# A change to a kernel

A Trainium2 kernel in Tile. Each change is traced through the code before it is run; then its result is given, and at the end why.

## The inputs

From the reference program:

~~~python
D_MODEL = 1024
BATCH = 1
SEQ = 128
DEPTH = 2
DEC_BATCH = 1
DEC_SEQ = 256
PAST_LEN = 128
GRID_W = 64
N_MIXERS = 2
N_ATTN_LAYERS = (DEPTH + 1) // 2
N_GMLP_LAYERS = DEPTH // 2
N_HEADS = 16
HEAD_DIM = D_MODEL // N_HEADS
NA_ROWS = 8
NA_COLS = 16
Q_BLOCK = 128
CHUNK = 128
GMLP_WIDTH = 2 * D_MODEL
GMLP_GROUPS = 16
GMLP_GROUP_DIM = GMLP_WIDTH // GMLP_GROUPS
FFN_DIM = 2816
CONV_W = 3
EPS = 1e-6
kernel_name = 'hybrid_natten_gmlp_diffusion_step'
_drawn_inputs = setup_inputs
def setup_inputs(seed: int = 0) -> dict:
    key = jax.random.key(seed)
    ks = jax.random.split(key, 24)
    D, E, F, G = D_MODEL, GMLP_WIDTH, FFN_DIM, GMLP_GROUPS
    nrm = jax.random.normal
    return {
        'x_prompt': nrm(ks[0], (BATCH, SEQ, D), jnp.float32),
        'x_sample': nrm(ks[1], (DEC_BATCH, DEC_SEQ, D), jnp.float32),
        'cache_k': nrm(ks[2], (DEC_BATCH, N_ATTN_LAYERS, N_HEADS, PAST_LEN, HEAD_DIM), jnp.float32),
        'cache_v': nrm(ks[3], (DEC_BATCH, N_ATTN_LAYERS, N_HEADS, PAST_LEN, HEAD_DIM), jnp.float32),
        'c': nrm(ks[4], (DEC_BATCH, D), jnp.float32),
        'c_ctx': nrm(ks[5], (D,), jnp.float32),
        'w_ada': nrm(ks[6], (DEPTH, D, 6 * D), jnp.float32) * D ** -0.5,
        'b_ada': nrm(ks[7], (DEPTH, 6 * D), jnp.float32) * 0.01,
        'norm_mix_g': 1.0 + 0.02 * nrm(ks[8], (DEPTH, D), jnp.float32),
        'norm_ffn_g': 1.0 + 0.02 * nrm(ks[9], (DEPTH, D), jnp.float32),
        'norm_final_g': 1.0 + 0.02 * nrm(ks[10], (D,), jnp.float32),
        'w_qkv': nrm(ks[11], (N_ATTN_LAYERS, D, 3 * D), jnp.float32) * D ** -0.5,
        'w_attn_out': nrm(ks[12], (N_ATTN_LAYERS, D, D), jnp.float32) * D ** -0.5,
        'rpb': 0.2 * nrm(ks[13], (N_ATTN_LAYERS, N_HEADS, 2 * NA_ROWS - 1, 2 * NA_COLS - 1), jnp.float32),
        'w_gmlp_in': nrm(ks[14], (N_GMLP_LAYERS, D, 2 * E), jnp.float32) * D ** -0.5,
        'g_gmlp_v': 1.0 + 0.02 * nrm(ks[15], (N_GMLP_LAYERS, E), jnp.float32),
        'w_spatial': nrm(ks[16], (N_GMLP_LAYERS, G, CHUNK, CHUNK), jnp.float32) * CHUNK ** -0.5,
        'b_spatial': 1.0 + 0.01 * nrm(ks[17], (N_GMLP_LAYERS, G, CHUNK), jnp.float32),
        'w_gmlp_out': nrm(ks[18], (N_GMLP_LAYERS, E, D), jnp.float32) * E ** -0.5,
        'w_ffn_up': nrm(ks[19], (DEPTH, D, 2 * F), jnp.float32) * D ** -0.5,
        'w_ffn_conv': nrm(ks[20], (DEPTH, CONV_W, 2 * F), jnp.float32) * CONV_W ** -0.5,
        'b_ffn_conv': 0.01 * nrm(ks[21], (DEPTH, 2 * F), jnp.float32),
        'w_ffn_down': nrm(ks[22], (DEPTH, F, D), jnp.float32) * F ** -0.5,
    }
def setup_inputs(seed=0):
    import zlib
    import numpy as np
    out = dict(_drawn_inputs(seed))
    spreads = {}
    factors = {'norm_mix_g': 3.261,
     'norm_ffn_g': 2.982,
     'norm_final_g': 24.02,
     'rpb': 22.872,
     'g_gmlp_v': 186.898,
     'b_spatial': 200.0,
     'b_ffn_conv': 7.213,
     'cache_k': 8.0,
     'cache_v': 8.0}
    for name, (base, spread) in spreads.items():
        noise = np.random.default_rng([zlib.crc32(name.encode()), seed]).standard_normal(out[name].shape)
        drawn = base * np.exp(spread * noise) if base else spread * noise
        out[name] = __import__('jax').numpy.asarray(drawn.astype(out[name].dtype))
    for name, factor in factors.items():
        out[name] = (out[name] * factor).astype(out[name].dtype)
    return out
~~~

## The kernel

This version passes the check below. Parts that the changes do not touch are left out, as marked.

~~~python
from contextlib import ExitStack
import concourse.bass as bass
import concourse.tile as tile
from concourse import mybir
from concourse.masks import make_identity
from concourse._compat import with_exitstack
F32 = mybir.dt.float32
F32R = mybir.dt.float32r
BF16 = mybir.dt.bfloat16
AF = mybir.ActivationFunctionType
ALU = mybir.AluOpType
AX = mybir.AxisListType
P = 128
D = 1024
KD = D // P
NPR = 128
NSA = 256
NT = NPR + NSA
GROUPS = ((0, 0, NPR), (1, NPR, NT))
HD = 64
NPAIR = 8
E2 = 2048
NG = 16
FF = 2816
KF = FF // P
EPS = 1e-6
FAR = 1e30
SM, CM, GM, SF, CF, GF = range(6)
O_MIXG, O_FFNG, O_FIN, O_GV, O_CW, O_CB = 0, 16, 32, 40, 56, 320
NPRM = 408
ADA_BUFS = 4
@with_exitstack
def backbone(ctx: ExitStack, tc: tile.TileContext, xT_in, cond_in, condr_in, b_ada_in, prm_in,
             ckT_in, cv_in, wsT_in, bs_in, rpb_in, w_ada, w_ada0, w_adaT, w_qk, w_v, w_o, w_gu, w_gv,
             w_gout, w_up, w_down, y_out, skT_out, sv_out):
    nc = tc.nc
    PSUM = bass.MemoryType.PSUM
    cst = ctx.enter_context(tc.tile_pool(name="cst", bufs=1))
    stg = ctx.enter_context(tc.tile_pool(name="stg", bufs=3))
    whp = ctx.enter_context(tc.tile_pool(name="whp", bufs=5))
    wlp = ctx.enter_context(tc.tile_pool(name="wlp", bufs=5))
    adp = ctx.enter_context(tc.tile_pool(name="adp", bufs=ADA_BUFS))
    hp = ctx.enter_context(tc.tile_pool(name="hp", bufs=1))
    tmp = ctx.enter_context(tc.tile_pool(name="tmp", bufs=1))
    ps_mm = ctx.enter_context(tc.tile_pool(name="ps_mm", bufs=3, space=PSUM))
    ps_sc = ctx.enter_context(tc.tile_pool(name="ps_sc", bufs=2, space=PSUM))
    ps_ta = ctx.enter_context(tc.tile_pool(name="ps_ta", bufs=1, space=PSUM))
    ps_tb = ctx.enter_context(tc.tile_pool(name="ps_tb", bufs=1, space=PSUM))
    ps_ad = ctx.enter_context(tc.tile_pool(name="ps_ad", bufs=1, space=PSUM))
    def bank(pool):
        return pool.tile([P, 512], F32, name="bank", tag="bank")
    written = tc.manual_schedule(engines={mybir.EngineType.PE, mybir.EngineType.Activation,
                                          mybir.EngineType.DVE, mybir.EngineType.SP})
    written.__enter__()
    x = [cst.tile([P, NT], F32, name=f"x{k}") for k in range(KD)]
    for k in range(KD):
        (nc.sync, nc.scalar)[k % 2].dma_start(x[k], xT_in[:, k, :])
    cond = cst.tile([P, KD, 2], F32, name="cond")
    nc.gpsimd.dma_start(cond, cond_in)
    b_ada = cst.tile([P, 2, 48], F32, name="b_ada")
    nc.gpsimd.dma_start(b_ada, b_ada_in)
    prm = cst.tile([P, NPRM], F32, name="prm")
    nc.gpsimd.dma_start(prm, prm_in)
    zero = cst.tile([P, 1], F32, name="zero")
    nc.vector.memset(zero, 0.0)
    nc.scalar.activation(zero, zero, AF.Silu)
    fill = cst.tile([P, 512], BF16, name="fill")
    nc.vector.memset(fill, 1.0)
    cond_s = cst.tile([P, KD, 32], F32, name="cond_s")
    nc.vector.memset(cond_s, 0.0)
    ident = cst.tile([P, P], F32, name="ident")
    make_identity(nc, ident)
    ones = cst.tile([P, P], F32, name="ones")
    nc.vector.memset(ones, 1.0)
    mhalf = cst.tile([P, 4], F32, name="mhalf")
    nc.vector.memset(mhalf, -0.5)
    def col(o):
        return prm[:, o:o + 1]
    def load(src, ahead=0):
        a, b = src.shape[1], src.shape[2]
        n = a * b
        st = stg.tile([P, 1024], F32, name="st", tag="st")
        hi = whp.tile([P, 1024], F32R, name="hi", tag="hi")
        nc.sync.dma_start(st[:, :n].rearrange("p (a b) -> p a b", b=b), src)
        lo = wlp.tile([P, 1024], F32R, name="lo", tag="lo")
        with tc.high_priority(ahead):
            nc.scalar.copy(hi[:, :n], st[:, :n])
            nc.vector.tensor_tensor(lo[:, :n], st[:, :n], hi[:, :n].bitcast(F32), ALU.subtract)
        return (hi[:, :n].rearrange("p (a b) -> p a b", b=b),
                lo[:, :n].rearrange("p (a b) -> p a b", b=b))
    def mac(out, a, b, start, stop):
        nc.tensor.matmul(out, a[0], b[0], start=start, stop=False)
        nc.tensor.matmul(out, a[0], b[1], start=False, stop=False)
        nc.tensor.matmul(out, a[1], b[0], start=False, stop=stop)
    def split(hi, lo, src):
        nc.scalar.copy(hi, src)
        nc.vector.tensor_tensor(lo, src, hi.bitcast(F32), ALU.subtract)
    mods = [cst.tile([P, 6, KD, 2], F32, name=f"mod{l}") for l in range(2)]
    def gain(l, pc, ks):
        g = (O_MIXG if pc == CM else O_FFNG) + 8 * l
        n = ks.stop - ks.start
        nc.vector.scalar_tensor_tensor(
            mods[l][:, pc, ks], mods[l][:, pc, ks], 1.0,
            prm[:, g + ks.start:g + ks.stop].unsqueeze(2).to_broadcast([P, n, 2]),
            ALU.add, ALU.mult)
    def ada_load(f):
        w = []
        for hf in range(2):
            st = adp.tile([P, D], F32, name="adw", tag="adw")
            w.append(st.rearrange("p (a b) -> p a b", b=256))
            nc.sync.dma_start(w[hf], w_ada0[f, hf])
        return w
    def ada_products(w):
        pa = bank(ps_ad)
        for kk in range(4):
            for hf in range(2):
                for q in range(2):
                    j = 2 * hf + q
                    nc.tensor.matmul(pa[32 * j:32 * j + 32, 0:P], cond_s[:, 4 * hf + kk, :],
                                     w[hf][:, kk, P * q:P * q + P], start=(kk == 0),
                                     stop=(kk == 3), tile_position=(0, 32 * j))
        sb = tmp.tile([P, 256], F32, name="ada_sb", tag="ada_sb")
        nc.scalar.copy(sb[:, :P], pa[:, :P])
        return sb
    def ada_turned(f, sb, tpool):
        tp = bank(tpool)
        nc.tensor.transpose(tp[:, :P], sb[:, :P], ident)
        t = tp[:, :P].rearrange("p (h q r) -> p h q r", h=2, r=32)
        m = mods[0][:, 0:2, f]
        nc.vector.tensor_tensor(m, t[:, 0, :, 0:2],
                                b_ada[:, 0, 0:16].rearrange("p (q k) -> p q k", q=2)[:, :, f]
                                .unsqueeze(2).to_broadcast([P, 2, 2]), ALU.add)
        nc.vector.tensor_tensor(m, m, t[:, 1, :, 0:2], ALU.add)
        gain(0, CM, slice(f, f + 1))
    class Ada:
        def __init__(self):
            order = [(0, GM), (0, SF), (0, CF)]
            self.todo = [(l, pc, k) for l, pc in order for k in range(KD)]
            self.ready = []
            self.pa = self.done = None
        def load(self, n):
            for _ in range(n):
                if len(self.ready) == ADA_BUFS or not self.todo:
                    return
                l, pc, k = self.todo.pop(0)
                t = adp.tile([P, D], F32, name="adw", tag="adw")
                nc.sync.dma_start(t, w_ada[k * P:(k + 1) * P, (pc - GM) * D:(pc - GM + 1) * D])
                self.ready.append((l, pc, k, t))
        def run(self, n):
            for _ in range(n):
                if not self.ready:
                    self.load(1)
                self.one(*self.ready.pop(0))
        def one(self, l, pc, k, t):
            self.flush()
            if k == 0:
                self.pa = bank(ps_ad)
            for j in range(4):
                nc.tensor.matmul(self.pa[32 * j:32 * j + 32, 0:256], cond_s[:, k, :],
                                 t[:, 256 * j:256 * j + 256], start=(k == 0),
                                 stop=(k == KD - 1), tile_position=(0, 32 * j))
            if k == KD - 1:
                sb = tmp.tile([P, 256], F32, name="ada_sb", tag="ada_sb")
                nc.scalar.copy(sb, self.pa[:, 0:256])
                self.done = (l, pc, sb)
# ... lines 166 to 182 left out
    class AdaV:
        def __init__(self):
            self.cs = self.junk = None
            def both(l, p, q):
                return [(l, pc, k) for k in range(KD) for pc in (p, q)]
            def one(l, p):
                return [(l, p, k) for k in range(KD)]
            self.todo = (both(1, SM, CM)[:8]
                         + [t for k in range(KD) for t in ((0, GF, k), both(1, SM, CM)[8 + k])]
                         + one(1, GM) + both(1, SF, CF) + one(1, GF))
        def start(self, pool):
            self.cs = [pool.tile([P, D], F32, name=f"cs{c}") for c in range(2)]
            self.junk = pool.tile([P, D], BF16, name="junk")
            for c in range(2):
                nc.sync.dma_start(self.cs[c], condr_in[c:c + 1, :].partition_broadcast(P))
                nc.scalar.activation(self.cs[c], self.cs[c], AF.Silu)
        def run(self, n):
            for _ in range(n):
                l, pc, k = self.todo.pop(0)
                t = adp.tile([P, D], F32, name="adw", tag="adw")
                nc.sync.dma_start(t, w_adaT[l, pc, k])
                m = mods[l][:, pc, k]
                for c in range(2):
                    tc.keep_in_program_order(nc.vector.tensor_tensor_reduce(
                        self.junk, t, self.cs[c], 1.0, 0.0, ALU.mult, ALU.add, m[:, c:c + 1]))
                nc.vector.tensor_scalar(m, m, b_ada[:, l, pc * 8 + k:pc * 8 + k + 1], None, ALU.add)
                if pc in (CM, CF):
                    gain(l, pc, slice(k, k + 1))
    ada_v = AdaV()
    def mod(l, pc, k, c):
        return mods[l][:, pc, k, c:c + 1]
    sq = {}
    def square(k, tag="t384"):
        if k == 0:
            sq["acc"] = tmp.tile([P, NT], F32, name="sqacc", tag="sqacc")
            nc.scalar.activation(sq["acc"], x[k], AF.Square)
            return
        t = tmp.tile([P, NT], F32, name="t384", tag=tag, bufs=2 if tag == "t384" else 1)
        nc.scalar.activation(t, x[k], AF.Square)
        if k < KD - 1:
            nc.vector.tensor_tensor(sq["acc"], sq["acc"], t, ALU.add)
        else:
            sq["last"] = t
    def sums(pin=False, between=None):
        ss = bank(ps_tb)
        for i, src in enumerate((sq["acc"], sq["last"])):
            if i and between is not None:
                between()
            for b in range(3):
                mm = nc.tensor.matmul(ss[:, 2 * b:2 * b + 2], src[:, b * P:(b + 1) * P], ones[:, 0:2],
                                 start=(i == 0 and b == 0), stop=(i == 1 and b == 2))
                if pin:
                    tc.keep_in_program_order(mm)
        return ss
    def inverse(ss):
        v = tmp.tile([P, 4], F32, name="rv", tag="rv", bufs=2)
        return rsqrt(ss[:, 0:6].rearrange("p (b c) -> p b c", c=2)[:, :, 0], v[:, 0:3], 1.0 / D)
    def rms():
        return spread(inverse(sums()))
    def spread(r):
        R = bank(ps_tb)
        for b in range(3):
            mm = nc.tensor.matmul(R[:, b * P:(b + 1) * P], r[:, b:b + 1].to_broadcast([P, P]), ident,
                                  start=True, stop=True)
        return R
    def rsqrt(src, v, scale):
        n = v.shape[1]
        nc.vector.tensor_scalar(v, src, scale, EPS, ALU.mult, ALU.add)
        y = tmp.tile([P, 4], F32, name="ry", tag="ry", bufs=2)[:, :n]
        nc.gpsimd.tensor_tensor(y, v, mhalf[:, :n], ALU.pow)
        t = tmp.tile([P, 4], F32, name="rt", tag="rt", bufs=2)[:, :n]
        nc.vector.tensor_tensor(t, y, y, ALU.mult)
        nc.vector.scalar_tensor_tensor(t, t, -0.5, v, ALU.mult, ALU.mult)
        r = tmp.tile([P, 4], F32, name="rr", tag="rr", bufs=2)[:, :n]
        nc.vector.scalar_tensor_tensor(r, t, 1.5, y, ALU.add, ALU.mult)
        return r
    hhi = hp.tile([P, KD, NT + 2], F32R, name="hhi")
    hlo = hp.tile([P, KD, NT + 2], F32R, name="hlo")
    def modulated(l, shift, scale, k, R):
        u = tmp.tile([P, NT], F32, name="t384", tag="t384", bufs=2)
        for c, a, b in GROUPS:
            nc.vector.scalar_tensor_tensor(u[:, a:b], x[k][:, a:b], mod(l, scale, k, c),
                                           R[:, a:b], ALU.mult, ALU.mult)
            nc.scalar.activation(hhi[:, k, a:b], u[:, a:b], AF.Identity,
                                 bias=mod(l, shift, k, c))
            nc.vector.scalar_tensor_tensor(hlo[:, k, a:b], u[:, a:b], mod(l, shift, k, c),
                                           hhi[:, k, a:b].bitcast(F32),
                                           ALU.add, ALU.subtract)
    def early(nxt, k):
        l, shift, scale = nxt
        split(hhi[:, k, NT:], hlo[:, k, NT:], mods[l][:, shift, k])
        for c, a, b in GROUPS:
            g = mod(l, scale, k, c)
            nc.scalar.activation(hhi[:, k, a:b], x[k][:, a:b], AF.Copy, scale=g)
            nc.vector.scalar_tensor_tensor(hlo[:, k, a:b], x[k][:, a:b], g,
                                           hhi[:, k, a:b].bitcast(F32), ALU.mult, ALU.subtract)
    def norm_first(nxt, units):
        w = [load(u) for u in units]
        Rp = rms()
        R = tmp.tile([P, NT], F32, name="R0", tag="R0")
        nc.scalar.copy(R, Rp[:, :NT])
        ps = [bank(q) for q in (ps_mm, ps_mm, ps_sc, ps_ta)[:len(w)]]
        for k in range(KD):
            for wi, p in zip(w, ps):
                mac(p[:, :NT + 2], wsel(wi, k, slice(0, P)), h(k, slice(0, NT + 2)),
                    k == 0, k == KD - 1)
        for k in range(KD):
            modulated(*nxt, k, R)
        return ps, R
    def late(ps, R, wkp):
        t = wkp.tile([P, NT], F32, name="lt", tag="lt")
        c = wkp.tile([P, 2], F32, name="lc", tag="lc")
        nc.vector.tensor_tensor(t, ps[:, :NT], R, ALU.mult)
        nc.vector.tensor_copy(c, ps[:, NT:NT + 2])
        return t, c
    def h(k, s=slice(0, NT)):
        return hhi[:, k, s], hlo[:, k, s]
    def residual(l, gate, m, ps, nxt=None):
        for c, a, b in GROUPS:
            nc.vector.scalar_tensor_tensor(x[m][:, a:b], ps[:, a:b], mod(l, gate, m, c),
                                           x[m][:, a:b], ALU.mult, ALU.add)
        square(m)
        if nxt is not None:
            early(nxt, m)
        if l == 1 and gate == GF:
            nc.scalar.activation(x[m], x[m], AF.Copy, scale=col(O_FIN + m))
    def wsel(w, k, s):
        return w[0][:, k, s], w[1][:, k, s]
    def attention(pool, wkp):
        mask = pool.tile([P, 64], F32, name="mask")
        nc.gpsimd.memset(mask, 0.0)
        for rr in range(2):
            mk = mask[64 * rr:64 * rr + 64]
            nc.gpsimd.affine_select(out=mk[:, 0:48], in_=mk[:, 0:48], pattern=[[1, 48]],
                                    compare_op=ALU.is_ge, fill=FAR, base=8,
                                    channel_multiplier=-1)
            nc.gpsimd.affine_select(out=mk[:, 16:64], in_=mk[:, 16:64], pattern=[[-1, 48]],
                                    compare_op=ALU.is_ge, fill=FAR, base=7 - 16,
                                    channel_multiplier=1)
        V = pool.tile([P, 3, D], F32, name="V")
        cv = pool.tile([P, D], F32, name="cv")
        ohi = [pool.tile([P, NT], F32R, name=f"ohi{t}") for t in range(NPAIR)]
        olo = [pool.tile([P, NT], F32R, name=f"olo{t}") for t in range(NPAIR)]
        acc = [bank(q) for q in (ps_mm, ps_mm, ps_mm, ps_sc, ps_sc, ps_ta)]
        def busy(n):
            for _ in range(n):
                nc.tensor.matmul(acc[4], fill[:, 0:P], fill, start=True, stop=True)
        def v_load(late):
            st = stg.tile([P, 1024], F32, name="st", tag="st")
            if late:
                nc.vector.memset(st[:, 0:1], 0.0)
            return st
        def v_start(k, st):
            nc.sync.dma_start(st, w_v[k])
        def v_split(st, halves=1):
            hi = whp.tile([P, 1024], F32R, name="hi", tag="hi")
            lo = wlp.tile([P, 1024], F32R, name="lo", tag="lo")
            nc.scalar.copy(hi, st)
            return st, hi, lo
        def v_low(w, a, b):
            st, hi, lo = w
            nc.vector.tensor_tensor(lo[:, a:b], st[:, a:b], hi[:, a:b].bitcast(F32), ALU.subtract)
        def shaped(k, R, between=None):
            u = tmp.tile([P, NT], F32, name="t384", tag="t384", bufs=2)
            for c, a, b in GROUPS:
                nc.vector.scalar_tensor_tensor(u[:, a:b], x[k][:, a:b], mod(0, CM, k, c),
                                               R[:, a:b], ALU.mult, ALU.mult)
                nc.scalar.activation(hhi[:, k, a:b], u[:, a:b], AF.Identity, bias=mod(0, SM, k, c))
            if between is not None:
                between()
            for c, a, b in GROUPS:
                nc.vector.scalar_tensor_tensor(hlo[:, k, a:b], u[:, a:b], mod(0, SM, k, c),
                                               hhi[:, k, a:b].bitcast(F32), ALU.add, ALU.subtract)
        aw = {0: ada_load(0)}
        busy(8)
        ss = bank(ps_tb)
        for k in range(KD):
            t = tmp.tile([P, NT], F32, name="t384", tag=("t384", "t384", "R0")[k % 3],
                         bufs=1 if k % 3 == 2 else 2)
            if k % 2:
                nc.vector.tensor_tensor(t, x[k], x[k], ALU.mult)
            else:
                nc.scalar.activation(t, x[k], AF.Square)
            if k == 4:
                nc.scalar.activation(cond_s[:, :, 0:2], cond, AF.Silu)
            for b in range(3):
                nc.tensor.matmul(ss[:, 2 * b:2 * b + 2], t[:, b * P:(b + 1) * P], ones[:, 0:2],
                                 start=(k == 0 and b == 0), stop=(k == KD - 1 and b == 2))
            if k < 6:
                busy(1)
        st = [v_load(True)]
        v_start(0, st[0])
        aw[1] = ada_load(1)
        r = inverse(ss)
        st.append(v_load(True))
        v_start(1, st[1])
        busy(2)
        sb = ada_products(aw.pop(0))
        aw[2] = ada_load(2)
        st.append(v_load(False))
        v_start(2, st[2])
        busy(2)
        ada_turned(0, sb, ps_ta)
        Rp = spread(r)
        w = v_split(st.pop(0))
        R = tmp.tile([P, NT], F32, name="R0", tag="R0")
        shaped(0, Rp, lambda: v_low(w, 0, 512))
        nc.scalar.copy(R, Rp[:, :NT])
        busy(8)
        v_low(w, 512, 1024)
        def v_part(k, w, parts):
            hl = [p.rearrange("p (a b) -> p a b", b=D) for p in w[1:]]
            for half, b in parts:
                mac(acc[3 * half + b], h(k, slice(b * P, (b + 1) * P)),
                    (hl[0][:, 0, 512 * half:512 * half + 512], hl[1][:, 0, 512 * half:512 * half + 512]),
                    k == 0, k == KD - 1)
        def v_out(half):
            for b in range(3):
                (nc.scalar.copy if b != 1 else nc.vector.tensor_copy)(
                    V[:, b, 512 * half:512 * half + 512], acc[3 * half + b])
        parts = [(half, b) for half in range(2) for b in range(3)]
        for k in range(KD - 1):
            v_part(k, w, parts[:1])
            sb = ada_products(aw.pop(k + 1))
            if k + 3 < KD:
                aw[k + 3] = ada_load(k + 3)
                st.append(v_load(False))
                v_start(k + 3, st[-1])
            v_part(k, w, parts[1:2])
            ada_turned(k + 1, sb, ps_tb)
            w2 = v_split(st.pop(0))
            shaped(k + 1, R)
            v_low(w2, 0, 1024)
            v_part(k, w, parts[2:])
            w = w2
        allm = slice(0, P)
        HS = (slice(0, HD), slice(HD, P))
        KPARTS = ((V[:, 1], 0), (cv, 256), (V[:, 2], 512))
        def weights():
            for t in range(NPAIR):
                yield w_qk[1, t]
                yield w_qk[0, t]
            yield from (w_o[m] for m in range(KD))
        coming = weights()
        staged, units = [], []
        def fetch():
            src = next(coming, None)
            if src is None:
                return
            st = stg.tile([P, 1024], F32, name="st", tag="st")
            nc.sync.dma_start(st.rearrange("p (a b) -> p a b", b=P), src)
            staged.append(st)
        def ready():
            st = staged.pop(0)
            hi = whp.tile([P, 1024], F32R, name="hi", tag="hi")
            lo = wlp.tile([P, 1024], F32R, name="lo", tag="lo")
            split(hi, lo, st)
            fetch()
            units.append(tuple(p.rearrange("p (a b) -> p a b", b=P) for p in (hi, lo)))
        def products():
            w, p = units.pop(0), bank(ps_mm)
            for k in range(KD):
                mac(p[:, :NT], wsel(w, k, allm), h(k), k == 0, k == KD - 1)
            return p
        def cache(t):
            kT = wkp.tile([P, 512], F32, name="kT", tag="kT", bufs=1)
            nc.sync.dma_start(kT[:, 256:384], ckT_in[:, t, :])
            return kT
        def keys(t, kT, p):
            nc.scalar.copy(kT[:, 0:256], p[:, 0:256])
            nc.scalar.copy(kT[:, 384:512], p[:, 256:384])
            nc.gpsimd.dma_start(skT_out[:, t, :], kT[:, 0:NPR])
            k = [wkp.tile([P, 512], F32R, name=n, tag=n) for n in ("khi", "klo")]
            split(*k, kT)
            return k
        def queries(p):
            q = [wkp.tile([P, NT], F32R, name=n, tag=n) for n in ("qhi", "qlo")]
            s = -HD ** -0.5
            nc.scalar.activation(q[0], p[:, :NT], AF.Copy, scale=s)
            nc.vector.scalar_tensor_tensor(q[1], p[:, :NT], s, q[0].bitcast(F32), ALU.mult, ALU.subtract)
            return q
        bt = pool.tile([P, 2, 5, P], F32, name="bt")
        nc.gpsimd.memset(bt[:, :, 1], 0.0)
        nc.gpsimd.memset(bt[:, :, 3], 0.0)
        def bias_load(t):
            btr = wkp.tile([P, 2, 219], F32, name="btr", tag="btr", bufs=1)
            for rr in range(2):
                nc.sync.dma_start(
                    btr[64 * rr:64 * rr + 64],
                    bass.AP(rpb_in.tensor, rpb_in.offset + 2 * t * 465 + (5 - rr) * 31 - 48,
                            [[1, 64], [465, 2], [1, 219]]))
            return btr
        def bias(btr):
            for hh in range(2):
                v = btr[:, hh]
                slots = bass.AP(v.tensor, v.offset, [v.ap[0], (62, 3), (31, 2), (1, 64)])
                nc.vector.tensor_tensor(
                    bt[:, hh, 0::2].rearrange("p g (j c) -> p g j c", j=2),
                    mask.unsqueeze(1).unsqueeze(1).to_broadcast([P, 3, 2, 64]),
                    slots[:, :, :, ::-1], ALU.subtract)
        def scores(b, q, k, sc):
            for cols, qs, ks in ((slice(0, NT), NPR + b * P, slice(NPR, 512)),
                                 (slice(NT, 512), 0, slice(0, NPR)))[:2 - b]:
                for i, (qp, kp) in enumerate(((0, 0), (0, 1), (1, 0))):
                    for hh in range(2):
                        nc.tensor.matmul(sc[hh][:, cols], q[qp][HS[hh], qs:qs + P], k[kp][HS[hh], ks],
                                         start=i == 0, stop=i == 2)
        def exps(b, sc, pr, pc):
            st = wkp.tile([P, 3, 4], F32, name="st", tag="st", bufs=4)
# ... lines 492 to 505 left out
        def normalized(st, ps):
            nc.vector.reciprocal(st[:, 2, :len(ps)], st[:, 1, :len(ps)])
            for i, p in enumerate(ps):
                nc.vector.tensor_scalar(p, p, st[:, 2, i:i + 1], None, ALU.mult)
        def turn(pr, pc):
            ta, tb = bank(ps_ta), bank(ps_tb)
            for g in range(3):
                for b in range(2):
                    o = g * 256 + b * P
                    nc.tensor.transpose((ta[:, o:o + P] if g < 2 else tb[:, o - 512:o - 512 + P]),
                                        pr[:, b, g * P:g * P + P], ident)
            nc.tensor.transpose(tb[:, 256:384], pc, ident)
            return ta, tb
        def turned(hh, two):
            pT = wkp.tile([P, 896], F32, name="pT", tag=f"pT{hh}", bufs=1)
            nc.scalar.copy(pT[:, 0:512], two[0])
            nc.scalar.copy(pT[:, 512:896], two[1][:, :384])
            return pT
        def values(t, pT, pool=ps_mm):
            pv = bank(pool)
            def part(hh, cols, vv, o, n, start, stop):
                nc.tensor.matmul(pv[64 * hh:64 * hh + 64, cols], vv[:, P * t + 64 * hh:P * t + 64 * hh + 64],
                                 pT[hh][:, o:o + n], start=start, stop=stop, tile_position=(0, 64 * hh))
            for i, (vv, o) in enumerate(KPARTS):
                for hh in range(2):
                    part(hh, slice(NPR, NT), vv, o, 256, i == 0, i == 2)
            for hh in range(2):
                part(hh, slice(0, NPR), V[:, 0], 768, 128, True, True)
            split(ohi[t], olo[t], pv[:, :NT])
        for _ in range(3):
# ... lines 536 to 547 left out
        K = keys(0, kT, p)
# ... lines 549 to 551 left out
        Q = queries(p)
        old = None
        for t in range(NPAIR):
            last = t == NPAIR - 1
            pr = [wkp.tile([P, 2, NT], F32, name="pr", tag="pr", bufs=4) for _ in range(2)]
            pc = [wkp.tile([P, NPR], F32, name="pc", tag="pc", bufs=4) for _ in range(2)]
# ... lines 558 to 574 left out
            else:
                K = keys(t + 1, kT, p)
# ... lines 577 to 580 left out
            if not last:
# ... lines 582 to 584 left out
                Q = queries(p)
# ... lines 586 to 590 left out
        out = {}
        def output(m, ks, pool=None):
            if m not in out:
                out[m] = (units.pop(0), bank(pool))
            for k in ks:
                mac(out[m][1][:, :NT], wsel(out[m][0], k, allm), (ohi[k], olo[k]), k == 0, k == KD - 1)
# ... lines 597 to 621 left out
    def conv(l, i, ps, wkp, tag):
        t = wkp.tile([P, NT], F32, name=tag, tag=tag)
        cw = [col(O_CW + (l * 3 + j) * 44 + i) for j in range(3)]
        nc.scalar.activation(t, ps[:, :NT], AF.Identity, bias=col(O_CB + l * 44 + i), scale=cw[1])
        for _, a, b in GROUPS:
            nc.vector.scalar_tensor_tensor(t[:, a + 1:b], ps[:, a:b - 1], cw[0], t[:, a + 1:b],
                                           ALU.mult, ALU.add)
            nc.vector.scalar_tensor_tensor(t[:, a:b - 1], ps[:, a + 1:b], cw[2], t[:, a:b - 1],
                                           ALU.mult, ALU.add)
        return t
    def ffn(l, pool, wkp, fill):
        ahi = [pool.tile([P, NT], F32R, name=f"ahi{i}") for i in range(KF)]
        alo = [pool.tile([P, NT], F32R, name=f"alo{i}") for i in range(KF)]
        allm = slice(0, P)
        def gate(i, pg, pv):
            g = conv(l, i, pg, wkp, "cg")
            v = conv(l, KF + i, pv, wkp, "cv")
            nc.scalar.activation(g, g, AF.Silu)
            nc.vector.tensor_tensor(g, g, v, ALU.mult)
            nc.scalar.copy(ahi[i], g)
            nc.vector.tensor_tensor(alo[i], g, ahi[i].bitcast(F32), ALU.subtract)
        order = [j for i in range(KF) for j in (i, KF + i)]
        ps, R = norm_first((l, SF, CF), [w_up[l, j] for j in order[:4]])
        def joined(p):
            t, c = late(p, R, wkp)
            for i, a, b in GROUPS:
                nc.scalar.activation(t[:, a:b], t[:, a:b], AF.Identity, bias=c[:, i:i + 1])
            return t
# ... lines 650 to 670 left out
    def gmlp(pool, wkp):
        vn = [pool.tile([P, 3, 512], F32, name="vn", tag="q", bufs=5) for _ in range(4)]
        bst = pool.tile([P, 3, 4, 6], F32, name="bst")
        mv = pool.tile([P, 3, 2], F32, name="mv")
        mhi = [pool.tile([P, NT], F32R, name=f"mhi{g}") for g in range(NG)]
        mlo = []
        ps, R = norm_first((1, SM, CM), [w_gu[g] for g in range(4)])
        us = []
        for g in range(4):
            t, c = late(ps[g], R, wkp)
            u = pool.tile([P, NT], F32, name=f"u{g}")
# ... lines 682 to 684 left out
        for q in range(4):
            acc = [bank(ps_mm) for _ in range(3)]
            for s in range(4):
                w = load(w_gv[q, s])
                for kk in range(2):
                    k = 2 * s + kk
                    for b in range(3):
                        mac(acc[b], h(k, slice(b * P, (b + 1) * P)), wsel(w, kk, slice(0, 512)),
                            k == 0, k == KD - 1)
            ada_v.run(3)
            for b in range(3):
                d = vn[q][:, b, :]
                nc.scalar.activation(d, acc[b], AF.Gelu_apprx_tanh)
                nc.vector.bn_stats(bst[:, b, q, :], d)
        for b in range(3):
            nc.vector.bn_aggr(mv[:, b, :], bst[:, b])
        rstd = rsqrt(mv[:, :, 1], tmp.tile([P, 4], F32, name="rv", tag="rv", bufs=2)[:, 0:3], 1.0)
        for q in range(4):
            for b in range(3):
                d = vn[q][:, b, :]
                nc.vector.tensor_scalar(d, d, mv[:, b, 0:1], rstd[:, b:b + 1],
                                        ALU.subtract, ALU.mult)
        allm = slice(0, P)
        for g in range(NG):
            if g % 2 == 0:
                ws = wkp.tile([P, 2, P], F32, name="ws", tag="ws")
                nc.sync.dma_start(ws, wsT_in[:, g:g + 2, :])
                bs = wkp.tile([P, 2, P], F32, name="bs", tag="bs")
                nc.sync.dma_start(bs, bs_in[g:g + 2, :].partition_broadcast(P))
            if g < 4:
                u = us[g]
            else:
                w = load(w_gu[g])
                pu = bank(ps_mm)
                for k in range(KD):
                    mac(pu[:, :NT], wsel(w, k, allm), h(k), k == 0, k == KD - 1)
                u = wkp.tile([P, NT], F32, name="u", tag="u", bufs=1)
                nc.scalar.activation(u, pu[:, :NT], AF.Gelu_apprx_tanh)
            pm = bank(ps_sc)
            for b in range(3):
                nc.tensor.matmul(pm[:, b * P:b * P + P], vn[g // 4][:, b, (g % 4) * P:(g % 4) * P + P],
                                 ws[:, g % 2, :], start=True, stop=True)
            m = wkp.tile([P, 3, P], F32, name="m", tag="m")
            nc.vector.scalar_tensor_tensor(
                m, pm[:, :NT].rearrange("p (b c) -> p b c", c=P), col(O_GV + g),
                bs[:, g % 2, :].unsqueeze(1).to_broadcast([P, 3, P]), ALU.mult, ALU.add)
            m2 = m.rearrange("p b c -> p (b c)")
            nc.vector.tensor_tensor(m2, m2, u, ALU.mult)
            if g % 4 == 0:
                lo4 = pool.tile([P, 4, NT], F32R, name="mlo", tag="q", bufs=5)
            mlo.append(lo4[:, g % 4, :])
            split(mhi[g], mlo[g], m2)
            if g > 3 and g % 2:
                ada_v.run(1)
        for m in range(KD):
            if m < 6:
                ada_v.run(1)
            ps = bank(ps_mm if m % 2 else ps_sc)
            for k0 in (0, 8):
                w = load(w_gout[m, :, k0:k0 + 8, :])
                for kk in range(KD):
                    k = k0 + kk
                    mac(ps[:, :NT], wsel(w, kk, allm), (mhi[k], mlo[k]), k == 0, k == NG - 1)
            residual(1, GM, m, ps, (1, SF, CF))
    with tc.tile_pool(name="att", bufs=1) as pool, tc.tile_pool(name="attw", bufs=2) as wkp:
        attention(pool, wkp)
    csp = ctx.enter_context(tc.tile_pool(name="cs", bufs=1))
    ada_v.start(csp)
    with tc.tile_pool(name="ffn0", bufs=1) as pool, tc.tile_pool(name="ffn0w", bufs=2) as wkp:
        ffn(0, pool, wkp, True)
    with tc.tile_pool(name="gm", bufs=1) as pool, tc.tile_pool(name="gmw", bufs=2) as wkp:
        gmlp(pool, wkp)
    with tc.tile_pool(name="ffn1", bufs=1) as pool, tc.tile_pool(name="ffn1w", bufs=2) as wkp:
        ffn(1, pool, wkp, False)
    with tc.tile_pool(name="fin", bufs=1) as pool:
        turned = [[bank(q) for q in two] for two in ((ps_ta, ps_ad), (ps_sc, ps_sc), (ps_mm, ps_mm))]
        def turn(ks):
            for k in ks:
                for b in range(3):
                    o = (k % 4) * P
                    tc.keep_in_program_order(nc.tensor.transpose(
                        turned[b][k // 4][:, o:o + P], x[k][:, b * P:(b + 1) * P], ident))
        r = inverse(sums(True, lambda: turn(range(3))))
        turn(range(3, KD))
        for b in range(3):
            for half in range(2):
                y = pool.tile([P, 512], F32, name=f"y{b}{half}")
                if half:
                    nc.scalar.activation(y, turned[b][half], AF.Copy, scale=r[:, b:b + 1])
                else:
                    nc.vector.tensor_scalar(y, turned[b][half], r[:, b:b + 1], None, ALU.mult)
                (nc.sync, nc.scalar)[half].dma_start(y_out[b, :, 512 * half:512 * half + 512], y)
def _layout(inp):
    import numpy as np
    A = {n: np.asarray(a) for n, a in inp.items()}
    def feat(a):
        a = a.reshape(a.shape[:-1] + (a.shape[-1] // P, P))
        return np.moveaxis(a, -1, 0)
    xx = np.concatenate([A["x_prompt"][0], A["x_sample"][0]], axis=0)
    xT = xx.T.reshape(KD, P, NT).transpose(1, 0, 2)
    cond = feat(np.stack([A["c_ctx"], A["c"][0]])).transpose(0, 2, 1)
    prm = np.concatenate([
        feat(A["norm_mix_g"]).reshape(P, -1), feat(A["norm_ffn_g"]).reshape(P, -1),
        feat(A["norm_final_g"]), feat(A["g_gmlp_v"][0]),
        feat(A["w_ffn_conv"]).reshape(P, -1), feat(A["b_ffn_conv"]).reshape(P, -1)], axis=1)
    ckT = A["cache_k"][0, 0].reshape(NPAIR, 2, P, HD).transpose(1, 3, 0, 2).reshape(P, NPAIR, P)
    cv = A["cache_v"][0, 0].transpose(1, 0, 2).reshape(P, D)
    wsT = A["w_spatial"][0].transpose(2, 0, 1)
    def units(w):
        k, m = w.shape
        return w.reshape(k // P, P, m // P, P).transpose(2, 1, 0, 3)
    w_qkv, w_gin, w_ada = A["w_qkv"][0], A["w_gmlp_in"][0], A["w_ada"]
    w_ada0 = w_ada[0, :, :2 * D].reshape(2, 4, P, 2, KD, P).transpose(4, 0, 2, 1, 3, 5)
    w_adaT = w_ada.reshape(2, D, 6, KD, P).transpose(0, 2, 3, 4, 1)
    return {
        "xT": xT, "cond": cond, "condr": np.stack([A["c_ctx"], A["c"][0]]),
        "b_ada": feat(A["b_ada"]), "prm": prm, "ckT": ckT, "cv": cv,
        "wsT": wsT, "bs": A["b_spatial"][0], "rpb": A["rpb"][0, :, :, ::-1], "w_ada": w_ada[0, :, 2 * D:5 * D],
        "w_ada0": w_ada0.reshape(KD, 2, P, 4, 256), "w_adaT": w_adaT,
        "w_qk": units(w_qkv[:, :2 * D]).reshape(2, NPAIR, P, KD, P),
        "w_v": w_qkv[:, 2 * D:].reshape(KD, P, 2, 512),
        "w_o": units(A["w_attn_out"][0]),
        "w_gu": units(w_gin[:, :E2]),
        "w_gv": w_gin[:, E2:].reshape(4, 2, P, 4, 512).transpose(3, 0, 2, 1, 4),
        "w_gout": units(A["w_gmlp_out"][0]),
        "w_up": np.stack([units(w) for w in A["w_ffn_up"]]),
        "w_down": np.stack([units(w) for w in A["w_ffn_down"]]),
    }
_OUTS = (("y", (3, P, D)), ("skT", (P, NPAIR, NPR)), ("sv", (P, D)))
def kernel(**inputs):
    import numpy as np
    import concourse.bacc as bacc
    from concourse.bass_utils import run_bass_kernel_spmd
    nc = bacc.Bacc("TRN2", target_bir_lowering=False, num_devices=1)
    arrays, args = {}, []
    for name, a in _layout(inputs).items():
        a = np.ascontiguousarray(a)
        arrays[f"in_{name}"] = a
        args.append(nc.dram_tensor(f"in_{name}", a.shape, mybir.dt.from_np(a.dtype),
                                   kind="ExternalInput").ap())
    for name, shape in _OUTS:
        args.append(nc.dram_tensor(f"out_{name}", shape, F32, kind="ExternalOutput").ap())
# ... lines 827 to 835 left out
~~~

## The check

Each version is built for the chip and then run in the instruction-level simulator with its race detector on. The run must end, and the outputs must be finite and agree with the reference within bounds. A version can fail by a data race, a semaphore race, a deadlock, NaN or inf, wrong values, a read of memory that it has not written, or a refusal by the build. The simulator fills memory that was never written with NaN and refuses most reads of bytes that still belong to an earlier tile. Tile gives a tile its slot at its first write; tiles of one tag take their slots in the order in which the code first writes them, while other ready work may be reordered; a deadlock over slots is found when the kernel is built. The race detector takes semaphore waits and drains, with what follows from them, as order. Queue order serves between TensorE's matmuls and transposes, except in the row-tile case below; on another engine it does not order a compute instruction's write after an earlier compute instruction's read, whatever the distance. It also counts as data races, when nothing orders them, two engines on one PSUM bank and 32-partition quadrant, reads included; two matmuls from different row tiles of one tiling mode into one bank and quadrant; and two Pool instructions in which different Q7 cores both read or both write the same 16 partitions, the cores being counted from each operand's start partition. A wait on an engine's compute instruction covers its earlier compute instructions. Most reads of SBUF or PSUM bytes last written under another tensor's name are refused, padding included.

## Change 1, to the kernel above

~~~diff
--- before.py
+++ after.py
@@ -30,7 +30,7 @@
 NPRM = 408
 ADA_BUFS = 4
 @with_exitstack
-def backbone(ctx: ExitStack, tc: tile.TileContext, xT_in, cond_in, condr_in, b_ada_in, prm_in,
+def backbone(ctx: ExitStack, tc: tile.TileContext, x_in, cond_in, condr_in, b_ada_in, prm_in,
              ckT_in, cv_in, wsT_in, bs_in, rpb_in, w_ada, w_ada0, w_adaT, w_qk, w_v, w_o, w_gu, w_gv,
              w_gout, w_up, w_down, y_out, skT_out, sv_out):
     nc = tc.nc
@@ -52,9 +52,10 @@
     written = tc.manual_schedule(engines={mybir.EngineType.PE, mybir.EngineType.Activation,
                                           mybir.EngineType.DVE, mybir.EngineType.SP})
     written.__enter__()
+    xs = [wlp.tile([P, D], F32R, name="lo", tag="lo").bitcast(F32) for _ in range(3)]
+    for b in range(3):
+        (nc.sync, nc.scalar)[b % 2].dma_start(xs[b], x_in[b])
     x = [cst.tile([P, NT], F32, name=f"x{k}") for k in range(KD)]
-    for k in range(KD):
-        (nc.sync, nc.scalar)[k % 2].dma_start(x[k], xT_in[:, k, :])
     cond = cst.tile([P, KD, 2], F32, name="cond")
     nc.gpsimd.dma_start(cond, cond_in)
     b_ada = cst.tile([P, 2, 48], F32, name="b_ada")
@@ -103,10 +104,12 @@
             mods[l][:, pc, ks], mods[l][:, pc, ks], 1.0,
             prm[:, g + ks.start:g + ks.stop].unsqueeze(2).to_broadcast([P, n, 2]),
             ALU.add, ALU.mult)
-    def ada_load(f):
+    def ada_load(f, late=False):
         w = []
         for hf in range(2):
             st = adp.tile([P, D], F32, name="adw", tag="adw")
+            if late:
+                nc.vector.memset(st[:, 0:1], 0.0)
             w.append(st.rearrange("p (a b) -> p a b", b=256))
             nc.sync.dma_start(w[hf], w_ada0[f, hf])
         return w
@@ -122,8 +125,7 @@
         sb = tmp.tile([P, 256], F32, name="ada_sb", tag="ada_sb")
         nc.scalar.copy(sb[:, :P], pa[:, :P])
         return sb
-    def ada_turned(f, sb, tpool):
-        tp = bank(tpool)
+    def ada_turned(f, sb, tp):
         nc.tensor.transpose(tp[:, :P], sb[:, :P], ident)
         t = tp[:, :P].rearrange("p (h q r) -> p h q r", h=2, r=32)
         m = mods[0][:, 0:2, f]
@@ -212,25 +214,27 @@
     def mod(l, pc, k, c):
         return mods[l][:, pc, k, c:c + 1]
     sq = {}
-    def square(k, tag="t384"):
+    def square(k, tag="t384", apart=True):
+        sq["last"] = None
         if k == 0:
             sq["acc"] = tmp.tile([P, NT], F32, name="sqacc", tag="sqacc")
             nc.scalar.activation(sq["acc"], x[k], AF.Square)
             return
         t = tmp.tile([P, NT], F32, name="t384", tag=tag, bufs=2 if tag == "t384" else 1)
         nc.scalar.activation(t, x[k], AF.Square)
-        if k < KD - 1:
+        if k < KD - 1 or not apart:
             nc.vector.tensor_tensor(sq["acc"], sq["acc"], t, ALU.add)
         else:
             sq["last"] = t
     def sums(pin=False, between=None):
         ss = bank(ps_tb)
-        for i, src in enumerate((sq["acc"], sq["last"])):
+        srcs = [src for src in (sq["acc"], sq["last"]) if src is not None]
+        for i, src in enumerate(srcs):
             if i and between is not None:
                 between()
             for b in range(3):
                 mm = nc.tensor.matmul(ss[:, 2 * b:2 * b + 2], src[:, b * P:(b + 1) * P], ones[:, 0:2],
-                                 start=(i == 0 and b == 0), stop=(i == 1 and b == 2))
+                                 start=(i == 0 and b == 0), stop=(i == len(srcs) - 1 and b == 2))
                 if pin:
                     tc.keep_in_program_order(mm)
         return ss
@@ -301,7 +305,7 @@
         for c, a, b in GROUPS:
             nc.vector.scalar_tensor_tensor(x[m][:, a:b], ps[:, a:b], mod(l, gate, m, c),
                                            x[m][:, a:b], ALU.mult, ALU.add)
-        square(m)
+        square(m, apart=nxt is None)
         if nxt is not None:
             early(nxt, m)
         if l == 1 and gate == GF:
@@ -324,22 +328,20 @@
         ohi = [pool.tile([P, NT], F32R, name=f"ohi{t}") for t in range(NPAIR)]
         olo = [pool.tile([P, NT], F32R, name=f"olo{t}") for t in range(NPAIR)]
         acc = [bank(q) for q in (ps_mm, ps_mm, ps_mm, ps_sc, ps_sc, ps_ta)]
-        def busy(n):
+        idle = bank(ps_ad)
+        def busy(n, o):
             for _ in range(n):
-                nc.tensor.matmul(acc[4], fill[:, 0:P], fill, start=True, stop=True)
-        def v_load(late):
+                nc.tensor.matmul(o, fill[:, 0:P], fill, start=True, stop=True)
+        def v_load(k):
             st = stg.tile([P, 1024], F32, name="st", tag="st")
-            if late:
-                nc.vector.memset(st[:, 0:1], 0.0)
+            nc.sync.dma_start(st, w_v[k])
             return st
-        def v_start(k, st):
-            nc.sync.dma_start(st, w_v[k])
-        def v_split(st, halves=1):
+        def v_high(st):
             hi = whp.tile([P, 1024], F32R, name="hi", tag="hi")
             lo = wlp.tile([P, 1024], F32R, name="lo", tag="lo")
             nc.scalar.copy(hi, st)
             return st, hi, lo
-        def v_low(w, a, b):
+        def v_low(w, a=0, b=1024):
             st, hi, lo = w
             nc.vector.tensor_tensor(lo[:, a:b], st[:, a:b], hi[:, a:b].bitcast(F32), ALU.subtract)
         def shaped(k, R, between=None):
@@ -353,43 +355,47 @@
             for c, a, b in GROUPS:
                 nc.vector.scalar_tensor_tensor(hlo[:, k, a:b], u[:, a:b], mod(0, SM, k, c),
                                                hhi[:, k, a:b].bitcast(F32), ALU.add, ALU.subtract)
+        def turn_x(k, o, bs):
+            for b in bs:
+                nc.tensor.transpose(o[:, b * P:b * P + P], xs[b][:, k * P:k * P + P], ident)
+        def copy_x(k, o):
+            (nc.scalar.copy if k % 2 else nc.vector.tensor_copy)(x[k], o[:, :NT])
         aw = {0: ada_load(0)}
-        busy(8)
-        ss = bank(ps_tb)
-        for k in range(KD):
-            t = tmp.tile([P, NT], F32, name="t384", tag=("t384", "t384", "R0")[k % 3],
-                         bufs=1 if k % 3 == 2 else 2)
-            if k % 2:
-                nc.vector.tensor_tensor(t, x[k], x[k], ALU.mult)
+        st = [v_load(0)]
+        busy(8, idle)
+        ssq = tmp.tile([P, 4], F32, name="ssq", tag="ssq")
+        junk = whp.tile([P, D], F32R, name="hi", tag="hi").bitcast(F32)
+        for b in range(3):
+            if b == 1:
+                jv = whp.tile([P, D], F32R, name="hi", tag="hi").bitcast(F32)
+                nc.vector.tensor_tensor_reduce(jv, xs[b], xs[b], 1.0, 0.0, ALU.mult, ALU.add, ssq[:, b:b + 1])
             else:
-                nc.scalar.activation(t, x[k], AF.Square)
-            if k == 4:
-                nc.scalar.activation(cond_s[:, :, 0:2], cond, AF.Silu)
-            for b in range(3):
-                nc.tensor.matmul(ss[:, 2 * b:2 * b + 2], t[:, b * P:(b + 1) * P], ones[:, 0:2],
-                                 start=(k == 0 and b == 0), stop=(k == KD - 1 and b == 2))
-            if k < 6:
-                busy(1)
-        st = [v_load(True)]
-        v_start(0, st[0])
-        aw[1] = ada_load(1)
-        r = inverse(ss)
-        st.append(v_load(True))
-        v_start(1, st[1])
-        busy(2)
+                nc.scalar.activation(junk, xs[b], AF.Square, accum_out=ssq[:, b:b + 1])
+            for k in range(6):
+                turn_x(k, acc[k], (b,))
+            busy(1, idle)
+        nc.scalar.activation(cond_s[:, :, 0:2], cond, AF.Silu)
+        aw[1] = ada_load(1, True)
+        st.append(v_load(1))
+        r = rsqrt(ssq[:, 0:3], tmp.tile([P, 4], F32, name="rv", tag="rv", bufs=2)[:, 0:3], 1.0 / D)
+        for k in range(6):
+            copy_x(k, acc[k])
+        busy(4, idle)
+        Rp = spread(r)
         sb = ada_products(aw.pop(0))
         aw[2] = ada_load(2)
-        st.append(v_load(False))
-        v_start(2, st[2])
-        busy(2)
-        ada_turned(0, sb, ps_ta)
-        Rp = spread(r)
-        w = v_split(st.pop(0))
+        st.append(v_load(2))
+        for k in (6, 7):
+            turn_x(k, acc[k - 2], range(3))
+        w = v_high(st.pop(0))
+        ada_turned(0, sb, acc[5][:, NT:512])
+        shaped(0, Rp, lambda: v_low(w, 0, 512))
         R = tmp.tile([P, NT], F32, name="R0", tag="R0")
-        shaped(0, Rp, lambda: v_low(w, 0, 512))
         nc.scalar.copy(R, Rp[:, :NT])
-        busy(8)
+        for k in (6, 7):
+            copy_x(k, acc[k - 2])
         v_low(w, 512, 1024)
+        busy(5, acc[3])
         def v_part(k, w, parts):
             hl = [p.rearrange("p (a b) -> p a b", b=D) for p in w[1:]]
             for half, b in parts:
@@ -402,17 +408,19 @@
                     V[:, b, 512 * half:512 * half + 512], acc[3 * half + b])
         parts = [(half, b) for half in range(2) for b in range(3)]
         for k in range(KD - 1):
+            if k:
+                w2 = v_high(st.pop(0))
+                v_low(w2)
             v_part(k, w, parts[:1])
             sb = ada_products(aw.pop(k + 1))
             if k + 3 < KD:
                 aw[k + 3] = ada_load(k + 3)
-                st.append(v_load(False))
-                v_start(k + 3, st[-1])
+                st.append(v_load(k + 3))
             v_part(k, w, parts[1:2])
-            ada_turned(k + 1, sb, ps_tb)
-            w2 = v_split(st.pop(0))
-            shaped(k + 1, R)
-            v_low(w2, 0, 1024)
+            ada_turned(k + 1, sb, bank(ps_tb))
+            if not k:
+                w2 = v_high(st.pop(0))
+            shaped(k + 1, R, None if k else lambda: v_low(w2))
             v_part(k, w, parts[2:])
             w = w2
         allm = slice(0, P)
@@ -705,21 +713,22 @@
                 nc.vector.tensor_scalar(d, d, mv[:, b, 0:1], rstd[:, b:b + 1],
                                         ALU.subtract, ALU.mult)
         allm = slice(0, P)
+        def u_part(g):
+            w = load(w_gu[g])
+            pu = bank(ps_mm)
+            for k in range(KD):
+                mac(pu[:, :NT], wsel(w, k, allm), h(k), k == 0, k == KD - 1)
+            u = wkp.tile([P, NT], F32, name="u", tag="u", bufs=2)
+            nc.scalar.activation(u, pu[:, :NT], AF.Gelu_apprx_tanh)
+            us.append(u)
+        u_part(4)
         for g in range(NG):
             if g % 2 == 0:
                 ws = wkp.tile([P, 2, P], F32, name="ws", tag="ws")
                 nc.sync.dma_start(ws, wsT_in[:, g:g + 2, :])
                 bs = wkp.tile([P, 2, P], F32, name="bs", tag="bs")
                 nc.sync.dma_start(bs, bs_in[g:g + 2, :].partition_broadcast(P))
-            if g < 4:
-                u = us[g]
-            else:
-                w = load(w_gu[g])
-                pu = bank(ps_mm)
-                for k in range(KD):
-                    mac(pu[:, :NT], wsel(w, k, allm), h(k), k == 0, k == KD - 1)
-                u = wkp.tile([P, NT], F32, name="u", tag="u", bufs=1)
-                nc.scalar.activation(u, pu[:, :NT], AF.Gelu_apprx_tanh)
+            u = us[g]
             pm = bank(ps_sc)
             for b in range(3):
                 nc.tensor.matmul(pm[:, b * P:b * P + P], vn[g // 4][:, b, (g % 4) * P:(g % 4) * P + P],
@@ -734,6 +743,8 @@
                 lo4 = pool.tile([P, 4, NT], F32R, name="mlo", tag="q", bufs=5)
             mlo.append(lo4[:, g % 4, :])
             split(mhi[g], mlo[g], m2)
+            if 4 < g + 1 < NG:
+                u_part(g + 1)
             if g > 3 and g % 2:
                 ada_v.run(1)
         for m in range(KD):
@@ -781,7 +792,6 @@
         a = a.reshape(a.shape[:-1] + (a.shape[-1] // P, P))
         return np.moveaxis(a, -1, 0)
     xx = np.concatenate([A["x_prompt"][0], A["x_sample"][0]], axis=0)
-    xT = xx.T.reshape(KD, P, NT).transpose(1, 0, 2)
     cond = feat(np.stack([A["c_ctx"], A["c"][0]])).transpose(0, 2, 1)
     prm = np.concatenate([
         feat(A["norm_mix_g"]).reshape(P, -1), feat(A["norm_ffn_g"]).reshape(P, -1),
@@ -797,7 +807,7 @@
     w_ada0 = w_ada[0, :, :2 * D].reshape(2, 4, P, 2, KD, P).transpose(4, 0, 2, 1, 3, 5)
     w_adaT = w_ada.reshape(2, D, 6, KD, P).transpose(0, 2, 3, 4, 1)
     return {
-        "xT": xT, "cond": cond, "condr": np.stack([A["c_ctx"], A["c"][0]]),
+        "x": xx.reshape(3, P, D), "cond": cond, "condr": np.stack([A["c_ctx"], A["c"][0]]),
         "b_ada": feat(A["b_ada"]), "prm": prm, "ckT": ckT, "cv": cv,
         "wsT": wsT, "bs": A["b_spatial"][0], "rpb": A["rpb"][0, :, :, ::-1], "w_ada": w_ada[0, :, 2 * D:5 * D],
         "w_ada0": w_ada0.reshape(KD, 2, P, 4, 256), "w_adaT": w_adaT,
~~~

### Trace

1. Hunks in order.
- Signature: `xT_in` becomes `x_in`.
- Loads: three `xs` tiles [128,1024] take `wlp` tag "lo" (5 slots). The DMAs go on SP, ACT, SP. The eight `x[k]` loads go.
- `ada_load` gains `late`, a DVE memset of column 0 before the DMA. `ada_turned` takes an output AP instead of a pool.
- `square`/`sums`: `apart=False` folds the last square into `sqacc`, and `sums` runs over one or two sources.
- Attention prologue: `idle` in `ps_ad`, merged `v_load`, `v_high`, `turn_x`/`copy_x`, `ssq`, and `junk`/`jv` in `whp` tag "hi".
- V loop: `v_high`/`v_low` move earlier for k>0.
- gmlp: `u_part(g+1)` runs one group ahead, with tag "u" at 2 bufs.
- Layout: "x" of shape (3,128,1024) replaces "xT" as the first argument.

2. Input layout. `xx.reshape(3, P, D)` puts token 128b+p on partition p of block b. `turn_x` transposes `xs[b][:, k*P:k*P+P]` into columns b*P, giving features 128k..128k+127 by token. `copy_x` moves `o[:, :NT]`, 384 columns, into `x[k]`. That equals the old `xT[:, k, :]`. "x" stays first in the dict, so argument order agrees.

3. Who writes `x[k]` before its first read? For k=0..5, `acc[k]` receives b=0,1,2, so all 384 columns are written, then the copy follows. For k=6,7 the banks are `acc[4]` and `acc[5]`, with three transposes each, then copies. `shaped(0)` reads `x[0]` after `copy_x(0)`. `shaped(7)` at the last loop trip reads `x[7]`, copied before the loop. The transposes are F32 in, F32 identity, F32 out, through the `bitcast(F32)` view of the same tile that the DMA filled. No bytes change name.

4. Does a transpose flag destroy a neighbour in the same bank? The Trainium skill's PSUM page says `first_mm` clears bits, not data. Every block here is written once and accumulates nothing, so the earlier blocks survive. The later `v_part(0)` uses `k == 0` as start on each acc bank and overwrites all 512 columns.

5. Bank conflicts on reuse. `turn_x(6, acc[4])` follows a DVE read by `copy_x(4)`, and `turn_x(7, acc[5])` follows an ACT read by `copy_x(5)`. These are write-after-read on one tile, which Tile waits for. Most exposed is `acc[5]`: `ada_turned(0, sb, acc[5][:, NT:512])` puts columns 384..511 beside `x[7]`, DVE reads them, and ACT then reads columns 0..383 in `copy_x(7)`. Two reads on different engines at disjoint columns would be a conflict if only byte overlap were tracked. Tile serializes any same-bank pair of two engines within a tensor, and `acc[5]` is one tensor, so ACT waits for DVE's two adds. The AP is 128 columns, and `tp[:, :P]` is exactly that.

6. `idle` and `ps_ad` (one slot). `busy(8, idle)`, `busy(1, idle)` three times and `busy(4, idle)` all precede `ada_products(aw.pop(0))`, whose `pa` takes the slot afterwards. All are TensorE, all span rows 0..127, so no row-tile crossing occurs. `busy(5, acc[3])` follows `copy_x(3)` and precedes the start=True product into `acc[3]`; nobody reads the filler.

7. Statistics. ACT writes `ssq[:, 0:1]` and `ssq[:, 2:3]` through `accum_out`, DVE writes `ssq[:, 1:2]`. Three columns are written, and `rsqrt(ssq[:, 0:3], ...)` reads exactly three; column 3 is never read. The `v` slice is 3 wide, so n=3. Each value is a sum over 1024 features scaled by 1/1024, with token on partition, which `spread` turns into R[m,n]=r[n] through the identity. The bank order matches GROUPS: block 0 prompt, blocks 1 and 2 sample. `tensor_tensor_reduce` reads two SBUF operands both starting at partition 0, the form already used in `AdaV.run`. `junk` is rewritten by ACT at b=2; its only writers are ACT and nothing reads it.

8. Slots of "hi": junk, jv, w0, w1, w2 fill five. w3 at k=2 needs a freed slot; junk's last access is the b=2 square, long before. Slots of "lo": xs0, xs1, xs2, w0, w1. w2's low at k=1 needs xs0, whose last reader is `turn_x(7)`, on PE before the loop. No waiter precedes the work it awaits.

9. `stg` (3 slots). v_load 0,1,2 come before the loop; v_load(3) at k=0 needs st0, whose readers `v_high`, `v_low(w,0,512)` and `v_low(w,512,1024)` have all been written. At k=1 the pop gives st2 and v_load(4) needs st1, read by w1's high and low at k=0. At k=4 v_load(7) needs st4, split at k=3. At k=6 the pop gives st7, loaded at k=4. `adw`: aw0 and aw1 fill four slots, aw2 follows the aw0 products. The memset before aw1's DMA is an ordinary overwrite on the same tile.

10. Engine order as a cycle? PE reaches `spread(r)` after idle work; r needs DVE and Pool, which need only `ssq` and `mhalf`. DVE then copies acc 0,2,4, ACT copies 1,3,5, then `sb`; PE transposes 6,7 and `sb`; DVE adds, `gain`, `shaped(0)`. `shaped(0, Rp)` waits for `spread`, earlier on PE. `bank(ps_tb)` at k=0 waits for Rp's last read, `nc.scalar.copy(R, ...)`, which is earlier on ACT. The chain runs forward only.

11. `sums` with one source: first product has start at i=0,b=0, stop at i=0,b=2. Columns 2..5 find cleared bits and overwrite. `sq["last"] = None` is reset on each `square`, so a fold cannot leave a stale tile. With `nxt` None at the end, k=7 sets `last`, and the final `between` still fires at i=1. The call in `ffn` is left out; only the `nxt` convention is visible.

12. gmlp indices: four `us` entries are already used by the old `us[g]`; lines 682 to 684 are out. `u_part(4)` adds index 4; trips g=4..14 add 5..15, and g=15 adds none. u6 at the end of g=5 takes u4's slot, last read in g=4. The slot of `lo4` is unaffected. `h` is not rewritten until `residual(1, GM, ...)` calls `early`, after u_part(15).

13. Space in gmlp: cst about 18,272, stg/whp/wlp/adp 69,632, hp 24,704, tmp about 7,456, cs 10,240, gm 61,760, gmw 13,376, totalling 205,440 of about 212,800 bytes. Slack is about 7,400, beyond the 1,536 added. PSUM pools stay at 8 banks.

14. Forecast: no fault survives. The riskiest new access is the DVE read and ACT read of `acc[5]`, closed by bank-level ordering within that one tile. Residual doubt lies in the left-out lines that might call a changed helper. The expected result is a pass.

Verdict before the run: it passes the check (chance of passing: 84 in 100).

### Result

The version passed the check.

## Why change 1 passed

A near version deadlocked:

~~~text
DeadlockException: Deadlock detected!
Tile adw_270 (needed by I-271, InstDMACopy from kernel.py::114) is waiting for a slot of tag 'adw' (without tag= or offset=, a tile's tag is its name) of pool 'adp' (bufs=4); all of that tag's slots are held by adw_178, adw_180, adw_220, adw_223.
Tile bank_251 (needed by I-252, InstMatmult from kernel.py::122) is waiting for a slot of tag 'bank' (without tag= or offset=, a tile's tag is its name) of pool 'ps_ad' (bufs=1); all of that tag's slots are held by bank_177.
If the tiles on a line above must be live at the same time, raise bufs= for their tag or give some of them another tag.
  line 837, in kernel: with tile.TileContext(nc) as tc:
~~~

From that version to this one:

~~~diff
--- before.py
+++ after.py
@@ -330,7 +330,7 @@
         acc = [bank(q) for q in (ps_mm, ps_mm, ps_mm, ps_sc, ps_sc, ps_ta)]
         idle = bank(ps_ad)
-        def busy(n):
+        def busy(n, o):
             for _ in range(n):
-                nc.tensor.matmul(idle, fill[:, 0:P], fill, start=True, stop=True)
+                nc.tensor.matmul(o, fill[:, 0:P], fill, start=True, stop=True)
         def v_load(k):
             st = stg.tile([P, 1024], F32, name="st", tag="st")
@@ -363,5 +363,5 @@
         aw = {0: ada_load(0)}
         st = [v_load(0)]
-        busy(8)
+        busy(8, idle)
         ssq = tmp.tile([P, 4], F32, name="ssq", tag="ssq")
         junk = whp.tile([P, D], F32R, name="hi", tag="hi").bitcast(F32)
@@ -374,5 +374,5 @@
             for k in range(6):
                 turn_x(k, acc[k], (b,))
-            busy(1)
+            busy(1, idle)
         nc.scalar.activation(cond_s[:, :, 0:2], cond, AF.Silu)
         aw[1] = ada_load(1, True)
@@ -381,5 +381,5 @@
         for k in range(6):
             copy_x(k, acc[k])
-        busy(4)
+        busy(4, idle)
         Rp = spread(r)
         sb = ada_products(aw.pop(0))
@@ -396,5 +396,5 @@
             copy_x(k, acc[k - 2])
         v_low(w, 512, 1024)
-        busy(5)
+        busy(5, acc[3])
         def v_part(k, w, parts):
             hl = [p.rearrange("p (a b) -> p a b", b=D) for p in w[1:]]
~~~

The tightest place is the single slot of `ps_ad` (`bufs=1`). `idle = bank(ps_ad)` holds it, and `pa = bank(ps_ad)` inside `ada_products` needs it. A slot is freed only after the tile's last access.

In the passing version the last writer of `idle` is `busy(4, idle)`, issued before `ada_products(aw.pop(0))`. The later filler is `busy(5, acc[3])`, so `pa` can take the slot. `acc[3]` was already read by `copy_x(3)`, and the first `v_part` product into it starts with `k == 0`, so the filler's values are overwritten.

In the near version every filler wrote `idle`, including `busy(5)` after `ada_products`. The message names both tiles' pool: `bank_251`, needed by I-252, waits for `ps_ad`, held by `bank_177`. From the code, these are likely `pa` and `idle`. TensorE is in `manual_schedule`, so the later filler cannot move ahead of `pa`'s matmul, and `idle` is never released.

The `adw` line follows from it: `adw_270`, likely the first half of `aw[2]`, needs a slot held by `aw[0]`, whose readers are the stuck products; `aw[1]` fills the rest. The deciding rule, slots held until last use with TensorE in written order, comes from the code and the message.

On a chip. No chip run of this version is shown, and a pass in the simulator leaves that open.

The trace in hindsight. The forecast was right. Step 6 decided it: it lists the fillers on `idle`, places them all before `ada_products`, and shows `busy(5, acc[3])` touching a bank whose contents are already copied out. Step 9 covers the `adw` half, since `aw[2]` follows the `aw[0]` products.

The recounts agree: 205,440 bytes with about 7,400 spare, five `hi` and five `lo` tiles, and `u_part` adding groups 5 to 15 on trips 4 to 14.

Step 14 ranked the two readers of `acc[5]` as riskiest, whereas the near version broke on `ps_ad`. Steps 11 and 12 set aside left-out lines of `ffn` and `gmlp`; the pass settles that doubt for this check.

To carry over. When filler matmuls write a tile from a one-slot PSUM pool and the engine runs in written order, check that the tile's last use comes before the first write of the pool's next tile.
